# Sums of squares for the RMS norms of the later stages moved from the Pool engine to the vector engine, through one shared helper

A Trainium2 kernel in raw Bass, reviewed for correctness before it was run.

## The reference

~~~python
import jax, jax.numpy as jnp
from jax import lax
import numpy as np
D_MODEL = 1024
BATCH = 1
SEQ = 256
DEPTH = 2
A_HEADS = 4
A_HEAD_DIM = 128
D_A = A_HEADS * A_HEAD_DIM
CHUNK = 128
B_GROUPS = 4
D_B = D_MODEL - D_A
B_CONV = 3
D_IN_AB = 2 * D_A + 3 * D_B
D_RNN = D_MODEL
LRU_HEADS = 8
LRU_HEAD_DIM = D_RNN // LRU_HEADS
C_CONV = 4
LRU_C = 8.0
N_GROUPS = 4
EXPERTS_PER_GROUP = 8
N_EXPERTS = N_GROUPS * EXPERTS_PER_GROUP
TOP_K = 2
D_EXPERT = 512
MOE_BLOCK = 128
N_EVEN = (DEPTH + 1) // 2
N_ODD = DEPTH // 2
EPS = 1e-6
def rms_norm(x, g):
    xf = x.astype(jnp.float32)
    y = xf * lax.rsqrt(jnp.mean(jnp.square(xf), axis=-1, keepdims=True) + EPS)
    return y.astype(x.dtype) * g
def layer_norm(x, g):
    xf = x.astype(jnp.float32)
    mu = jnp.mean(xf, axis=-1, keepdims=True)
    var = jnp.mean(jnp.square(xf - mu), axis=-1, keepdims=True)
    return ((xf - mu) * lax.rsqrt(var + EPS)).astype(x.dtype) * g
def causal_conv(x, w):
    k_width = w.shape[0]
    t_len = x.shape[1]
    xp = jnp.pad(x, ((0, 0), (k_width - 1, 0), (0, 0)))
    y = xp[:, 0:t_len] * w[0]
    for k in range(1, k_width):
        y = y + xp[:, k:k + t_len] * w[k]
    return y
def mixer_ab(h, w_in, a_ln_g, a_ws, a_ws_b, b_conv_w, w_out):
    bsz, t_len, _ = h.shape
    z = h @ w_in
    u, v, gate_b, gate_c, xb = jnp.split(
        z, [D_A, 2 * D_A, 2 * D_A + D_B, 2 * D_A + 2 * D_B], axis=-1)
    u = jax.nn.gelu(u)
    v = layer_norm(jax.nn.gelu(v), a_ln_g)
    vc = v.reshape(bsz, t_len // CHUNK, CHUNK, A_HEADS, A_HEAD_DIM)
    causal = jnp.tril(jnp.ones((CHUNK, CHUNK), dtype=bool))
    ws = jnp.where(causal, a_ws, 0.0)
    mixed = jnp.einsum('hts,bcshd->bcthd', ws, vc) + a_ws_b.T[:, :, None]
    y_a = u * mixed.reshape(bsz, t_len, D_A)
    y_b = gate_b * causal_conv(gate_c * xb, b_conv_w)
    return jnp.concatenate([y_a, y_b], axis=-1) @ w_out
def mixer_rglru(h, w_in, conv_w, conv_b, w_a, b_a, w_x, b_x, lam, w_out):
    bsz, t_len, _ = h.shape
    gate, xr = jnp.split(h @ w_in, [D_RNN], axis=-1)
    gate = jax.nn.gelu(gate)
    xr = causal_conv(xr, conv_w) + conv_b
    xh = xr.reshape(bsz, t_len, LRU_HEADS, LRU_HEAD_DIM)
    r = jax.nn.sigmoid(jnp.einsum('bthi,hij->bthj', xh, w_a).reshape(bsz, t_len, D_RNN) + b_a)
    i = jax.nn.sigmoid(jnp.einsum('bthi,hij->bthj', xh, w_x).reshape(bsz, t_len, D_RNN) + b_x)
    log_a = (LRU_C * r.astype(jnp.float32)) * jax.nn.log_sigmoid(lam.astype(jnp.float32))
    a = jnp.exp(log_a)
    b = jnp.sqrt(-jnp.expm1(2.0 * log_a)) * (i * xr).astype(jnp.float32)
    def combine(left, right):
        a_l, b_l = left
        a_r, b_r = right
        return a_l * a_r, a_r * b_l + b_r
    _, hseq = lax.associative_scan(combine, (a, b), axis=1)
    return (gate * hseq.astype(h.dtype)) @ w_out
def hierarchical_moe(h, w_rg, b_rg, w_re, b_re, w_gate, w_up, w_down):
    bsz, t_len, d = h.shape
    n_tok = bsz * t_len
    xt = h.reshape(n_tok, d)
    g_logits = (xt @ w_rg + b_rg).astype(jnp.float32)
    g_idx = jnp.argmax(g_logits, axis=-1)
    g_prob = jnp.take_along_axis(jax.nn.softmax(g_logits, axis=-1), g_idx[:, None], axis=-1)
    e_logits = (xt @ w_re + b_re).astype(jnp.float32).reshape(n_tok, N_GROUPS, EXPERTS_PER_GROUP)
    e_sel = jnp.take_along_axis(e_logits, g_idx[:, None, None], axis=1)[:, 0]
    top_val, top_idx = lax.top_k(e_sel, TOP_K)
    gates = g_prob * jax.nn.softmax(top_val, axis=-1)
    expert_ids = g_idx[:, None].astype(jnp.int32) * EXPERTS_PER_GROUP + top_idx.astype(jnp.int32)
    n_slots = n_tok * TOP_K
    n_blocks = -(-n_slots // MOE_BLOCK) + N_EXPERTS
    flat_e = expert_ids.reshape(n_slots)
    flat_tok = jnp.repeat(jnp.arange(n_tok, dtype=jnp.int32), TOP_K)
    flat_g = gates.reshape(n_slots)
    order = jnp.argsort(flat_e)
    sorted_e = flat_e[order]
    counts = jnp.bincount(flat_e, length=N_EXPERTS)
    starts = jnp.cumsum(counts) - counts
    padded = (counts + MOE_BLOCK - 1) // MOE_BLOCK * MOE_BLOCK
    pad_ends = jnp.cumsum(padded)
    pad_starts = pad_ends - padded
    dest = pad_starts[sorted_e] + (jnp.arange(n_slots, dtype=jnp.int32) - starts[sorted_e])
    slot_tok = jnp.full((n_blocks * MOE_BLOCK,), n_tok, jnp.int32).at[dest].set(flat_tok[order])
    slot_g = jnp.zeros((n_blocks * MOE_BLOCK,), jnp.float32).at[dest].set(flat_g[order])
    block_e = jnp.minimum(
        jnp.searchsorted(pad_ends, jnp.arange(n_blocks, dtype=jnp.int32) * MOE_BLOCK, side='right'),
        N_EXPERTS - 1)
    x_pad = jnp.concatenate([xt, jnp.zeros((1, d), xt.dtype)], axis=0)
    def expert_block(args):
        tok_b, g_b, e = args
        xb = x_pad[tok_b]
        hid = jax.nn.silu(xb @ w_gate[e]) * (xb @ w_up[e])
        return (hid @ w_down[e]) * g_b[:, None].astype(xb.dtype)
    y = lax.map(expert_block, (slot_tok.reshape(n_blocks, MOE_BLOCK),
                               slot_g.reshape(n_blocks, MOE_BLOCK), block_e))
    out = jax.ops.segment_sum(y.reshape(-1, d), slot_tok, num_segments=n_tok + 1)[:n_tok]
    return out.reshape(bsz, t_len, d)
def first_inputs(seed: int = 0) -> dict:
    key = jax.random.key(seed)
    ks = jax.random.split(key, 26)
    def nrm(k, shape, scale):
        return jax.random.normal(k, shape, jnp.float32) * scale
    a8 = jax.random.uniform(ks[17], (N_ODD, D_RNN), jnp.float32, 0.9, 0.999)
    a_base = a8 ** (1.0 / LRU_C)
    c_lambda = jnp.log(a_base) - jnp.log1p(-a_base)
    return {
        "x": nrm(ks[0], (BATCH, SEQ, D_MODEL), 1.0),
        "norm_mix_g": 1.0 + nrm(ks[1], (DEPTH, D_MODEL), 0.05),
        "norm_ffn_g": 1.0 + nrm(ks[2], (DEPTH, D_MODEL), 0.05),
        "norm_final_g": 1.0 + nrm(ks[3], (D_MODEL,), 0.05),
        "ab_w_in": nrm(ks[4], (N_EVEN, D_MODEL, D_IN_AB), D_MODEL ** -0.5),
        "a_ln_g": 1.0 + nrm(ks[5], (N_EVEN, D_A), 0.05),
        "a_ws": nrm(ks[6], (N_EVEN, A_HEADS, CHUNK, CHUNK), CHUNK ** -0.5),
        "a_ws_b": 1.0 + nrm(ks[7], (N_EVEN, A_HEADS, CHUNK), 0.1),
        "b_conv_w": nrm(ks[8], (N_EVEN, B_CONV, D_B), B_CONV ** -0.5),
        "ab_w_out": nrm(ks[9], (N_EVEN, D_A + D_B, D_MODEL), (D_A + D_B) ** -0.5),
        "c_w_in": nrm(ks[10], (N_ODD, D_MODEL, 2 * D_RNN), D_MODEL ** -0.5),
        "c_conv_w": nrm(ks[11], (N_ODD, C_CONV, D_RNN), C_CONV ** -0.5),
        "c_conv_b": nrm(ks[12], (N_ODD, D_RNN), 0.01),
        "c_w_a": nrm(ks[13], (N_ODD, LRU_HEADS, LRU_HEAD_DIM, LRU_HEAD_DIM), LRU_HEAD_DIM ** -0.5),
        "c_b_a": nrm(ks[14], (N_ODD, D_RNN), 0.01),
        "c_w_x": nrm(ks[15], (N_ODD, LRU_HEADS, LRU_HEAD_DIM, LRU_HEAD_DIM), LRU_HEAD_DIM ** -0.5),
        "c_b_x": nrm(ks[16], (N_ODD, D_RNN), 0.01),
        "c_lambda": c_lambda,
        "c_w_out": nrm(ks[18], (N_ODD, D_RNN, D_MODEL), D_RNN ** -0.5),
        "moe_w_rg": nrm(ks[19], (DEPTH, D_MODEL, N_GROUPS), D_MODEL ** -0.5),
        "moe_b_rg": nrm(ks[20], (DEPTH, N_GROUPS), 0.01),
        "moe_w_re": nrm(ks[21], (DEPTH, D_MODEL, N_EXPERTS), D_MODEL ** -0.5),
        "moe_b_re": nrm(ks[22], (DEPTH, N_EXPERTS), 0.01),
        "moe_w_gate": nrm(ks[23], (DEPTH, N_EXPERTS, D_MODEL, D_EXPERT), D_MODEL ** -0.5),
        "moe_w_up": nrm(ks[24], (DEPTH, N_EXPERTS, D_MODEL, D_EXPERT), D_MODEL ** -0.5),
        "moe_w_down": nrm(ks[25], (DEPTH, N_EXPERTS, D_EXPERT, D_MODEL), D_EXPERT ** -0.5),
    }
def first_block(x, norm_mix_g, norm_ffn_g, norm_final_g,
              ab_w_in, a_ln_g, a_ws, a_ws_b, b_conv_w, ab_w_out,
              c_w_in, c_conv_w, c_conv_b, c_w_a, c_b_a, c_w_x, c_b_x, c_lambda, c_w_out,
              moe_w_rg, moe_b_rg, moe_w_re, moe_b_re, moe_w_gate, moe_w_up, moe_w_down):
    for layer in range(DEPTH):
        idx = layer // 2
        h = rms_norm(x, norm_mix_g[layer])
        if layer % 2 == 0:
            x = x + mixer_ab(h, ab_w_in[idx], a_ln_g[idx], a_ws[idx], a_ws_b[idx],
                             b_conv_w[idx], ab_w_out[idx])
        else:
            x = x + mixer_rglru(h, c_w_in[idx], c_conv_w[idx], c_conv_b[idx], c_w_a[idx],
                                c_b_a[idx], c_w_x[idx], c_b_x[idx], c_lambda[idx], c_w_out[idx])
        h = rms_norm(x, norm_ffn_g[layer])
        x = x + hierarchical_moe(h, moe_w_rg[layer], moe_b_rg[layer], moe_w_re[layer],
                                 moe_b_re[layer], moe_w_gate[layer], moe_w_up[layer],
                                 moe_w_down[layer])
    return rms_norm(x, norm_final_g)
POOL_WINDOWS = (2, 4, 8, 16)
POOL_GROUPS = len(POOL_WINDOWS)
POOL_GROUP_DIM = D_MODEL // 8
POOL_DIM = POOL_GROUPS * POOL_GROUP_DIM
POOL_WMAX = max(POOL_WINDOWS)
HEAD_DIM = 64
N_Q_HEADS = D_MODEL // 128
N_KV_HEADS = 2
GQA_GROUP = N_Q_HEADS // N_KV_HEADS
ATTN_DIM = N_Q_HEADS * HEAD_DIM
KV_DIM = N_KV_HEADS * HEAD_DIM
WINDOW = 128
BLOCK = 128
ROPE_THETA = 500000.0
ROT_DIM = HEAD_DIM // 4
N_BRANCHES = 2
IN_DIM = POOL_DIM + ATTN_DIM + 2 * KV_DIM + N_BRANCHES * D_MODEL
D_FF = 2816
def rmsnorm(x, g):
    xf = x.astype(jnp.float32)
    y = xf * lax.rsqrt(jnp.mean(xf * xf, axis=-1, keepdims=True) + EPS)
    return (y * g.astype(jnp.float32)).astype(x.dtype)
def swiglu(h, w_gu, w_down):
    g, u = jnp.split(h @ w_gu, 2, axis=-1)
    return (jax.nn.silu(g) * u) @ w_down
def pool_mixer(u, w_grp, scale):
    B, S, _ = u.shape
    uf = u.astype(jnp.float32)
    c = jnp.cumsum(uf, axis=1)
    c_pad = jnp.pad(c, ((0, 0), (POOL_WMAX, 0), (0, 0)))
    t = jnp.arange(S)
    outs = []
    for g, w in enumerate(POOL_WINDOWS):
        lo, hi = g * POOL_GROUP_DIM, (g + 1) * POOL_GROUP_DIM
        win_sum = c[:, :, lo:hi] - c_pad[:, POOL_WMAX - w:POOL_WMAX - w + S, lo:hi]
        count = jnp.minimum(t + 1, w).astype(jnp.float32)[None, :, None]
        outs.append(win_sum / count - uf[:, :, lo:hi])
    d = jnp.stack(outs, axis=2).astype(u.dtype)
    y = jnp.einsum('bsgc,gcd->bsgd', d, w_grp).reshape(B, S, POOL_DIM)
    return y * scale
def partial_rope(x, cos, sin):
    half = ROT_DIM // 2
    x1 = x[..., :half].astype(jnp.float32)
    x2 = x[..., half:ROT_DIM].astype(jnp.float32)
    c = cos[None, :, None, :]
    s = sin[None, :, None, :]
    rot = jnp.concatenate([x1 * c - x2 * s, x2 * c + x1 * s], axis=-1).astype(x.dtype)
    return jnp.concatenate([rot, x[..., ROT_DIM:]], axis=-1)
def swa_sink_attention(q, k, v, sinks):
    B, S = q.shape[0], q.shape[1]
    nb = S // BLOCK
    qb = q.reshape(B, nb, BLOCK, N_KV_HEADS, GQA_GROUP, HEAD_DIM)
    def with_prev(t):
        tb = t.reshape(B, nb, BLOCK, N_KV_HEADS, HEAD_DIM)
        prev = jnp.pad(tb[:, :-1], ((0, 0), (1, 0), (0, 0), (0, 0), (0, 0)))
        return jnp.concatenate([prev, tb], axis=2)
    kb, vb = with_prev(k), with_prev(v)
    s = jnp.einsum('bnqhgd,bnkhd->bnhgqk', qb, kb).astype(jnp.float32) * (HEAD_DIM ** -0.5)
    qi = jnp.arange(BLOCK)[:, None]
    ki = jnp.arange(2 * BLOCK)[None, :]
    diff = qi + BLOCK - ki
    band = (diff >= 0) & (diff < WINDOW)
    valid = (jnp.arange(nb)[:, None, None] > 0) | (ki[None] >= BLOCK)
    mask = band[None] & valid
    s = jnp.where(mask[None, :, None, None], s, -jnp.inf)
    sink = sinks.astype(jnp.float32).reshape(1, 1, N_KV_HEADS, GQA_GROUP, 1, 1)
    m = jnp.maximum(jnp.max(s, axis=-1, keepdims=True), sink)
    p = jnp.exp(s - m)
    denom = jnp.sum(p, axis=-1, keepdims=True) + jnp.exp(sink - m)
    p = (p / denom).astype(v.dtype)
    o = jnp.einsum('bnhgqk,bnkhd->bnqhgd', p, vb)
    return o.reshape(B, S, ATTN_DIM)
def second_inputs(seed: int = 0) -> dict:
    key = jax.random.key(seed)
    ks = jax.random.split(key, 17)
    f32 = jnp.float32
    def w(k, shape, fan_in):
        return jax.random.normal(k, shape, f32) * (fan_in ** -0.5)
    def gain(k, shape):
        return 1.0 + 0.05 * jax.random.normal(k, shape, f32)
    L = DEPTH
    return {
        "x": jax.random.normal(ks[0], (BATCH, SEQ, D_MODEL), f32),
        "ln_ffn1": gain(ks[1], (L, D_MODEL)),
        "w_ffn1_gu": w(ks[2], (L, D_MODEL, 2 * D_FF), D_MODEL),
        "w_ffn1_down": w(ks[3], (L, D_FF, D_MODEL), D_FF),
        "ln_mix": gain(ks[4], (L, D_MODEL)),
        "w_in": w(ks[5], (L, D_MODEL, IN_DIM), D_MODEL),
        "pool_w": w(ks[6], (L, POOL_GROUPS, POOL_GROUP_DIM, POOL_GROUP_DIM), POOL_GROUP_DIM),
        "pool_scale": 1.0 + 0.1 * jax.random.normal(ks[7], (L, POOL_DIM), f32),
        "w_pool_branch": w(ks[8], (L, POOL_DIM, D_MODEL), POOL_DIM),
        "q_norm": gain(ks[9], (L, HEAD_DIM)),
        "k_norm": gain(ks[10], (L, HEAD_DIM)),
        "sinks": 0.5 * jax.random.normal(ks[11], (L, N_Q_HEADS), f32),
        "w_attn_branch": w(ks[12], (L, ATTN_DIM, D_MODEL), ATTN_DIM),
        "w_out": w(ks[13], (L, D_MODEL, D_MODEL), D_MODEL),
        "ln_ffn2": gain(ks[14], (L, D_MODEL)),
        "w_ffn2_gu": w(ks[15], (L, D_MODEL, 2 * D_FF), D_MODEL),
        "w_ffn2_down": w(ks[16], (L, D_FF, D_MODEL), D_FF),
    }
def second_block(x, ln_ffn1, w_ffn1_gu, w_ffn1_down, ln_mix, w_in, pool_w, pool_scale,
              w_pool_branch, q_norm, k_norm, sinks, w_attn_branch, w_out,
              ln_ffn2, w_ffn2_gu, w_ffn2_down):
    B, S, _ = x.shape
    pos = jnp.arange(S, dtype=jnp.float32)
    inv_freq = ROPE_THETA ** (-jnp.arange(0, ROT_DIM, 2, dtype=jnp.float32) / ROT_DIM)
    ang = pos[:, None] * inv_freq[None, :]
    cos, sin = jnp.cos(ang), jnp.sin(ang)
    splits = [POOL_DIM, POOL_DIM + ATTN_DIM, POOL_DIM + ATTN_DIM + KV_DIM,
              POOL_DIM + ATTN_DIM + 2 * KV_DIM]
    for l in range(DEPTH):
        x = x + 0.5 * swiglu(rmsnorm(x, ln_ffn1[l]), w_ffn1_gu[l], w_ffn1_down[l])
        h = rmsnorm(x, ln_mix[l])
        z = h @ w_in[l]
        u_pool, q, k, v, gate_logits = jnp.split(z, splits, axis=-1)
        a = pool_mixer(u_pool, pool_w[l], pool_scale[l]) @ w_pool_branch[l]
        q = rmsnorm(q.reshape(B, S, N_Q_HEADS, HEAD_DIM), q_norm[l])
        k = rmsnorm(k.reshape(B, S, N_KV_HEADS, HEAD_DIM), k_norm[l])
        v = v.reshape(B, S, N_KV_HEADS, HEAD_DIM)
        q = partial_rope(q, cos, sin)
        k = partial_rope(k, cos, sin)
        b = swa_sink_attention(q, k, v, sinks[l]) @ w_attn_branch[l]
        g_pool, g_attn = jnp.split(jax.nn.sigmoid(gate_logits), N_BRANCHES, axis=-1)
        x = x + (g_pool * a + g_attn * b) @ w_out[l]
        x = x + 0.5 * swiglu(rmsnorm(x, ln_ffn2[l]), w_ffn2_gu[l], w_ffn2_down[l])
    return x
def setup_inputs(seed=0):
    out = dict(first_inputs(seed))
    for name, value in second_inputs(seed + 1).items():
        if name != "x":
            out[name + "_2"] = value
    return out
def reference(
    x, norm_mix_g, norm_ffn_g, norm_final_g, ab_w_in, a_ln_g, a_ws, a_ws_b, b_conv_w, ab_w_out,
    c_w_in, c_conv_w, c_conv_b, c_w_a, c_b_a, c_w_x, c_b_x, c_lambda, c_w_out, moe_w_rg,
    moe_b_rg, moe_w_re, moe_b_re, moe_w_gate, moe_w_up, moe_w_down, ln_ffn1_2, w_ffn1_gu_2,
    w_ffn1_down_2, ln_mix_2, w_in_2, pool_w_2, pool_scale_2, w_pool_branch_2, q_norm_2,
    k_norm_2, sinks_2, w_attn_branch_2, w_out_2, ln_ffn2_2, w_ffn2_gu_2, w_ffn2_down_2,
):
    x = first_block(
        x, norm_mix_g, norm_ffn_g, norm_final_g, ab_w_in, a_ln_g, a_ws, a_ws_b, b_conv_w,
        ab_w_out, c_w_in, c_conv_w, c_conv_b, c_w_a, c_b_a, c_w_x, c_b_x, c_lambda, c_w_out,
        moe_w_rg, moe_b_rg, moe_w_re, moe_b_re, moe_w_gate, moe_w_up, moe_w_down,
    )
    return second_block(
        x, ln_ffn1_2, w_ffn1_gu_2, w_ffn1_down_2, ln_mix_2, w_in_2, pool_w_2, pool_scale_2,
        w_pool_branch_2, q_norm_2, k_norm_2, sinks_2, w_attn_branch_2, w_out_2, ln_ffn2_2,
        w_ffn2_gu_2, w_ffn2_down_2,
    )
_drawn_inputs = setup_inputs
def setup_inputs(seed=0):
    import zlib
    import numpy as np
    out = dict(_drawn_inputs(seed))
    spreads = {}
    factors = {'c_b_a': 8.0,
     'c_b_x': 5.849,
     'moe_b_rg': 4.089,
     'q_norm_2': 8.0,
     'k_norm_2': 8.0,
     'sinks_2': 46.118}
    for name, (base, spread) in spreads.items():
        noise = np.random.default_rng([zlib.crc32(name.encode()), seed]).standard_normal(out[name].shape)
        drawn = base * np.exp(spread * noise) if base else spread * noise
        out[name] = __import__('jax').numpy.asarray(drawn.astype(out[name].dtype))
    for name, factor in factors.items():
        out[name] = (out[name] * factor).astype(out[name].dtype)
    return out
~~~

## The kernel before

This version passed the check below.

Parts that the change does not touch are left out, as marked.

~~~python
import numpy as np
import concourse.bass as bass
from concourse import mybir
from concourse.alu_op_type import AluOpType as ALU
F32 = mybir.dt.float32
I32 = mybir.dt.int32
BF16 = mybir.dt.bfloat16
F32R = mybir.dt.float32r
ACTF = mybir.ActivationFunctionType
X = mybir.AxisListType.X
P = 128
D = 1024
KD = D // P
T = 256
TT = T // P
EPS = 1e-6
D_A = 512
NA = D_A // P
N_GROUPS, PER_GROUP = 4, 8
N_EXP = N_GROUPS * PER_GROUP
D_EXP = 512
FE = D_EXP // P
CAP = 32
QUAD = P // CAP
QUADS = N_EXP // QUAD
D_FF = 2816
GF = 2
N_GRP = D_FF // P // GF
HD = 64
N_Q, N_KV = 8, 2
N_HEADS = N_Q + N_KV
WINDOWS = (2, 4, 8, 16)
EDGE = max(WINDOWS)
ROT = HD // 4
HALF_ROT = ROT // 2
NEG = -1e30
RING = 6
CHUNK = 256
RING_F = KD * CHUNK
EXP_F = KD * D_EXP
WORK_F = 8320
SCRATCH_F = 10080
def constant_table():
    i = np.arange(P)
    parts = [("ident", np.eye(P)), ("ones", np.ones((P, P))), ("mean", np.full((P, P), 1.0 / D))]
    parts.append(("causal", (i[None, :] <= i[:, None]) * 1.0))
    parts.append(("before", (i[:, None] < i[None, :]) * 1.0))
    parts.append(("eps", np.full((P, 1), EPS)))
    parts.append(("iota", np.tile(np.arange(CAP, dtype=np.float64), (P, 1))))
    parts.append(("rank_g", np.tile(N_GROUPS - np.arange(N_GROUPS), (P, 1))))
    parts.append(("rank_e", np.tile(N_EXP - np.arange(N_EXP), (P, 1))))
# ... lines 52 to 57 left out
    parts.append(("rcount", np.tile(cnt.reshape(1, -1), (P, 1))))
# ... lines 59 to 112 left out
class Signal:
    def __init__(self, nc, name, known, step=1):
        self.sem, self.step, self.n = nc.alloc_semaphore(name), step, 0
# ... lines 116 to 130 left out
def build(nc, a, out, known):
    G, V, S, TE = nc.gpsimd, nc.vector, nc.scalar, nc.tensor
    PE, ACT, DVE, POOL, SP = (Waiting(e) for e in (nc.tensor, nc.scalar, nc.vector, nc.gpsimd, nc.sync))
# ... lines 134 to 143 left out
    vec = signal("vec")
    pooled = signal("pooled")
    consts_loaded, small_loaded, rows_loaded = (signal(n, 16) for n in ("consts_loaded", "small_loaded", "rows_loaded"))
    x_loaded = [signal(f"x{i}_loaded", 16) for i in range(2)]
# ... lines 148 to 166 left out
    xflat, _ = place("xT", KD * T)
    hflat, _ = place("hT", KD * T)
    xT, hT = k_view(xflat, T), k_view(hflat, T)
    work, work_at = place("work", WORK_F)
    rinv, _ = place("rinv", T + 8)
# ... lines 172 to 194 left out
    ps = nc.alloc_psum_tensor("ps", [P, 8, 512], F32)
    bank = [ps[:, b, :] for b in range(8)]
    again_done = {(l, tag): (nc.alloc_semaphore(f"pe_{tag}{l}"), nc.alloc_semaphore(f"act_{tag}{l}"),
                             nc.alloc_semaphore(f"dve_{tag}{l}"),
                             [nc.alloc_semaphore(f"matrix{s}_{tag}{l}") for s in range(RING)],
                             nc.alloc_semaphore(f"shift_{tag}{l}"))
                  for l in range(2) for tag in ("more", "rest")}
    turns = nc.alloc_semaphore("turns")
# ... lines 203 to 209 left out
    PAD_B = 2
# ... lines 211 to 215 left out
    PAD_C = 3
# ... lines 217 to 233 left out
    NORM_F = 7168
    square_sum, final_sum = work[:, NORM_F:NORM_F + 2 * T], work[:, NORM_F + 2 * T:NORM_F + 3 * T]
    root, mean_of = work[:, NORM_F + 3 * T:NORM_F + 4 * T + TT], work[:, NORM_F + 3 * T:NORM_F + 4 * T]
    rinv_squared = final_sum
# ... lines 238 to 240 left out
    U, L = N_HEADS, T + EDGE
# ... lines 242 to 254 left out
    p1 = wk(N_Q * 2 * P)
    sq = of_tokens(p1)
    prob = [wk(N_Q * P).rearrange("p (h k) -> p h k", h=N_Q), p1.rearrange("p (h k) -> p h k", h=N_Q)]
    poolT, poolY, oT = (k_view(wk(4 * T), T) for _ in range(3))
# ... lines 259 to 262 left out
    y_halves = [k_view(place(f"y_{h}", KD * T, F32R, work_at + 4 * j * KD * T)[0], T) for j, h in enumerate(("hi", "lo"))]
    ms = small_q[:, 0:TT * U].rearrange("p (a u) -> p a u", a=TT)
    stat = small_q[:, TT * U:TT * U + 64]
    rt = [small_q[:, 104 + i * TT * U * HALF_ROT:104 + (i + 1) * TT * U * HALF_ROT].rearrange(
# ... lines 267 to 273 left out
    AS_LOADED = [key for key, _, split in chunks if key in [("lru", 8 + c) for c in range(4)] and not split]
# ... lines 275 to 285 left out
    STAGES = ["ab", "moe0", "lru", "moe1", "f10", "m0", "f20", "f11", "m1", "f21"]
    LATER = STAGES[4:]
    AS_COLUMNS = ("ab", "m0", "m1")
    ROUTED = {"moe0": 0, "moe1": 1}
    before = dict(zip(STAGES, ["in"] + STAGES))
    GAIN = {"ab": small_of("norm_mix_g", 0, KD), "moe0": small_of("norm_ffn_g", 0, KD),
            "lru": small_of("norm_mix_g", KD, KD), "moe1": small_of("norm_ffn_g", KD, KD)}
    for l in range(2):
        GAIN[f"f1{l}"] = small_of("ln_ffn1_2", l * KD, KD)
        GAIN[f"m{l}"] = small_of("ln_mix_2", l * KD, KD)
        GAIN[f"f2{l}"] = small_of("ln_ffn2_2", l * KD, KD)
    GAIN["f10"] = both[0]
    FINAL = small_of("norm_final_g")
    def after_of(s):
        return STAGES[STAGES.index(s) + 1] if s != STAGES[-1] else None
    halves_free = {"ab": None, "lru": None, "f10": None,
                   "m0": (("f10", "u", N_GRP - 1), 1), "f20": (("m0", 12), 1), "f11": (("f20", "u", N_GRP - 1), 1),
                   "m1": (("f11", "u", N_GRP - 1), 1), "f21": (("m1", 12), 1)}
    hT_free = {"lru": (products, "h_tok", "moe0", 3),
               "f10": (products, "h_tok", "moe1", 3)}
    def x_event(s, q):
        p = before[s]
        if p == "in":
            return (x_loaded[q // 2],)
# ... lines 310 to 312 left out
    def seq(ins, *event):
        ins.then_inc(vec.up(*event), 1)
        DVE.e.wait_ge(vec.sem, vec.n)
        DVE.seen[vec.name] = vec.n
    def pool_seq(ins, *event):
        ins.then_inc(pooled.up(*event), 1)
        POOL.e.wait_ge(pooled.sem, pooled.n)
    def pair(ap, q):
        return ap[:, 2 * q:2 * q + 2, :]
    def two(b):
        return b.rearrange("p (f t) -> p f t", f=2)
    EXTRA = [((2, 3), (4, 5), (0, 1)), ((4, 5), (0, 1), (2, 3))]
    N_MATRIX = 2 * QUADS * RING
    LAST_PAIR = 2 * QUADS - 1
    def places(l):
# ... lines 328 to 330 left out
        for n in range(N_MATRIX):
            if len(taken) == N_MATRIX:
                break
            if taken[n] not in spare or len(taken) <= N_MATRIX - 9:
                taken.append(taken[n])
        last, after = {}, []
# ... lines 337 to 340 left out
    PLACES = [places(l) for l in range(2)]
    def matrix_event(l, pr, s):
        ring, i = PLACES[l][0][pr * RING + s]
        at = {"a": 0, "b": 3, "x": 6}[ring] + i
        return (expert_ring + extra)[at], (matrix_loaded + extra_loaded)[at]
    FURTHER = [expert_ring[0:3] + expert_ring[4:6] + [extra[EXTRA[l][1][0] // 2]] for l in range(2)]
    def read_by(l, n):
        pr, s = divmod(n, RING)
        return ("gu", l, pr, s // 2) if s < 4 else ("down", l, pr)
    def last_of(l, *where):
        return read_by(l, PLACES[l][2][where])
    PT_BANK = (0, 1, 4, 5, 6, 7)
    BRANCH_BANK = ((2, 3, 0, 1), (4, 5, 6, 7))
    def pe_program(_):
        emptied = [()] * 8
        def claim(b, *by):
            if emptied[b]:
                PE.wait_ge(*emptied[b])
            emptied[b] = by
        def triple(o, w, x, start, stop, **kw):
            mm(o, w[0], x[0], start=start, stop=False, **kw)
            mm(o, w[0], x[1], start=False, stop=False, **kw)
            return mm(o, w[1], x[0], start=False, stop=stop, **kw)
        def square_mean(s, b):
            claim(b, acted, "rms", s)
            PE.wait_ge(vec if s in ("ab", "lru") else pooled, "ss", s)
            mm(bank[b][:, 0:T], C("mean"), square_sum[:, 0:T], start=True, stop=False)
            ins = mm(bank[b][:, 0:T], C("mean"), square_sum[:, T:2 * T], start=False, stop=True)
            if s in AS_COLUMNS:
                for tt in range(TT):
                    for j in range(2):
                        ins = mm(bank[b][:, T + tt:T + tt + 1], square_sum[:, j * T + tt * P:j * T + (tt + 1) * P],
                                 C("mean")[:, 0:1], start=j == 0, stop=j == 1)
            if s == "f10":
                PE.wait_ge(vec, "final_sum")
                ins = mm(bank[b][:, T:2 * T], C("mean"), final_sum, start=True, stop=True)
            ins.then_inc(products.up("ms", s), 1)
        def tile_products(key, b, ready, x=h_halves, ks=range(KD)):
            w = weights(key)
            for f in range(2):
                PE.wait_ge(remainder, key, f)
                for n, k in enumerate(ks):
                    PE.wait_ge(*ready(k))
                    ins = triple(bank[b][:, f * T:(f + 1) * T], [v[:, f, k, :] for v in w],
                                 [v[:, k, :] for v in x], n == 0, n == KD - 1)
                ins.then_inc(products.up(key, f), 1)
        def token_products(key, b, s):
            w = weights(key)
            PE.wait_ge(remainder, key, 1)
            for tt in range(TT):
                for k in range(KD):
# ... lines 392 to 426 left out
        def sums_of_tokens(s, q):
            if q == 2:
                for tt in range(TT):
                    claim(5 * tt, acted, "rms", s, tt)
                PE.wait_ge(pooled, "ss", s)
            else:
                PE.wait_ge(acted, "sq", s, 3)
            x = k_view(square_sum, T) if q == 2 else pair(squares_of_moe, 3)
            for tt in range(TT):
                for j in range(2):
                    ins = mm(bank[5 * tt][:, 0:1], x[:, j, tt * P:(tt + 1) * P], C("mean")[:, 0:1],
                             start=q == 2 and j == 0, stop=q == 3 and j == 1)
                if q == 3:
                    ins.then_inc(products.up("ms", s, tt), 1)
        def ab():
            for j in range(2):
# ... lines 443 to 500 left out
        def moe(l):
# ... lines 502 to 511 left out
            b7 = bank[7]
            mm(b7[:, 0:N_EXP], C("before"), chosen[:, 0, :], start=True, stop=True)
            mm(b7[:, N_EXP:2 * N_EXP], C("ones"), chosen[:, 0, :], start=True, stop=False)
            mm(b7[:, N_EXP:2 * N_EXP], C("before"), chosen[:, 1, :], start=False, stop=True)
            mm(b7[:, 2 * N_EXP:3 * N_EXP], C("ones"), chosen[:, 0, :], start=True, stop=False)
            mm(b7[:, 2 * N_EXP:3 * N_EXP], C("ones"), chosen[:, 1, :], start=False, stop=True).then_inc(
# ... lines 518 to 646 left out
        def ffn(s):
# ... lines 648 to 654 left out
            def down(g):
# ... lines 656 to 663 left out
                for n, (f, k) in enumerate(steps):
# ... lines 665 to 667 left out
                    if last and n % 4 == 3:
                        ins.then_inc(products.up(key, "q", n // 4), 1)
                    elif not last and k == KD - 1:
                        ins.then_inc(products.up(key, f), 1)
            gate_up_of(0)
# ... lines 673 to 680 left out
        def mix(l):
            s = f"m{l}"
            for j in range(13):
# ... lines 684 to 714 left out
                if j == 11:
                    PE.wait_ge(dense_loaded[place_of[s, "pool_w"]], s, "pool_w")
                    wp = k_view(slot((s, "pool_w"))[:, 0:4 * P], P)
                    PE.wait_ge(pooled, "pool", s)
                    for b in range(2):
                        claim(b, vec, "poolY", s, 2 * b + 1)
# ... lines 721 to 784 left out
    def act_program(_):
# ... lines 786 to 791 left out
        def hi(key, halves=(0, 1)):
            ACT.wait_ge(dense_loaded[place_of[key]], *key)
            for f in halves:
                if turn[key] >= 2:
                    ACT.wait_ge(products, *used(halved[turn[key] - 2], f))
                if key[0] in ("lru", "f10"):
                    ACT.wait_ge(products, *last_of(0 if key[0] == "lru" else 1, "b", turn[key] % 2))
                S.copy(half_of(key, f, 0), tile_of(slot(key), key, f)).then_inc(rounded.up(key, f), 1)
        def square_for_tokens(s, q):
            if q == 0:
                table(ACTF.Sqrt)
            ACT.wait_ge(*x_event(s, q))
            S.activation(pair(squares_of_moe, q), pair(xT, q), ACTF.Square).then_inc(acted.up("sq", s, q), 1)
        def gained(s, q):
            ACT.wait_ge(*x_event(s, q))
            if s == "lru":
                ACT.wait_ge(products, *last_of(0, "b", 2))
            elif s == "f10":
                ACT.wait_ge(products, *last_of(1, "b", 2))
                ACT.wait_ge(vec, "gain_both")
# ... lines 812 to 816 left out
        def squares(s):
            if s in hT_free:
                ACT.wait_ge(*hT_free[s])
            elif s != "ab":
                ACT.wait_ge(products, "ms", before[s])
            for q in range(4):
                S.activation(pair(hT, q), pair(xT, q), ACTF.Square).then_inc(acted.up("sq", s, q), 1)
        def rms_later(s, b):
            ACT.wait_ge(products, "ms", s)
            n = T + TT if s in AS_COLUMNS else T
            S.activation(root[:, 0:n], bank[b][:, 0:n], ACTF.Sqrt, bias=C("eps")).then_inc(acted.up("rms", s), 1)
# ... lines 828 to 940 left out
        def moe(l):
            s = f"moe{l}"
            for tt in range(TT):
                ACT.wait_ge(products, "ms", s, tt)
                S.activation(root[:, T + tt:T + tt + 1], bank[5 * tt][:, 0:1], ACTF.Sqrt, bias=C("eps")).then_inc(
                    acted.up("rms", s, tt), 1)
# ... lines 947 to 968 left out
        def quad(l, qd):
# ... lines 970 to 982 left out
            if qd == QUADS - 1:
                hi(("f10", "g", 0) if l else ("lru", 0))
            ACT.wait_ge(products, "down", l, 2 * qd + 1)
            S.copy(y_slots[:, 0:512], bank[6]).then_inc(acted.up("y", l, qd), 1)
# ... lines 987 to 1007 left out
        def ffn(s):
            if s == "f10":
                for q in range(4):
                    gained(s, q)
# ... lines 1012 to 1021 left out
            for n in range(N_GRP):
                if n:
                    hi((s, "d", n - 1))
                else:
                    hi((s, "g", 1))
                    rms_later(s, 3)
                    hi((s, "u", 1))
                    if s == "f10":
                        rms_final()
                silu(n)
# ... lines 1032 to 1065 left out
        def mix(l):
            s = f"m{l}"
            hi((s, 1))
            for j in range(13):
# ... lines 1070 to 1083 left out
                if j == 3:
                    ACT.wait_ge(acted, "qkv", s, 2)
                    S.activation(sq.rearrange("p a u c -> p (a u) c"), qk.rearrange("p a u c -> p (a u) c"),
                                 ACTF.Square).then_inc(acted.up("qk_sq", s), 1)
                    mf = ms.rearrange("p a u -> p (a u)")
                    ACT.wait_ge(vec, "qk_ms", s)
                    S.activation(mf, mf, ACTF.Sqrt).then_inc(acted.up("qk_rms", s), 1)
# ... lines 1091 to 1112 left out
        ab()
        for l in range(2):
            moe(l)
            if l == 0:
                lru()
        for l in range(2):
            ffn(f"f1{l}")
            mix(l)
            ffn(f"f2{l}")
    def dve_program(_):
        def lo(key, halves=(0, 1)):
            for f in halves:
                DVE.wait_ge(rounded, key, f)
                V.tensor_tensor(half_of(key, f, 1), tile_of(slot(key), key, f), half_of(key, f, 0).bitcast(F32),
                                ALU.subtract).then_inc(remainder.up(key, f), 1)
        def lo_pair(event, halves, src, q):
            DVE.wait_ge(rounded, *event)
            V.tensor_tensor(pair(halves[1], q), pair(src, q), pair(halves[0], q).bitcast(F32),
                            ALU.subtract).then_inc(remainder.up(*event), 1)
        def less(s, q):
            for k in (2 * q, 2 * q + 1):
                DVE.wait_ge(rounded, "h", s, k)
                DVE.wait_ge(*x_event(s, q))
                V.scalar_tensor_tensor(h_halves[1][:, k, :], xT[:, k, :], GAIN[s][:, k:k + 1], h_halves[0][:, k, :].bitcast(F32),
                                       ALU.mult, ALU.subtract).then_inc(remainder.up("h", s, k), 1)
        def reciprocal_later(s):
            DVE.wait_ge(acted, "rms", s)
            n = T + TT if s in AS_COLUMNS else T
            seq(V.reciprocal(root_inverse[:, 0:n], root[:, 0:n]), "rinv", s)
        def add_to_x(s, q, b, scale):
            if s == "f10":
                DVE.wait_ge(vec, "x_final", 2 * q + 1)
            xs_ = xflat[:, q * 2 * T:(q + 1) * 2 * T]
            V.scalar_tensor_tensor(xs_, bank[b], scale, xs_, ALU.mult, ALU.add).then_inc(vec.up("x", s, q), 1)
        def project(s, first, ahead, scale):
            for j in range(4):
                if j < len(ahead):
                    lo(ahead[j])
                DVE.wait_ge(products, (s, first + j), 1)
                add_to_x(s, j, 1 + j, scale)
                if after_of(s) in LATER:
                    less(after_of(s), j)
                else:
                    for k in (2 * j, 2 * j + 1):
                        DVE.wait_ge(vec, "x", s, j)
                        V.tensor_scalar(hT[:, k, :], xT[:, k, :], GAIN[after_of(s)][:, k:k + 1], None, ALU.mult).then_inc(
                            vec.up("h", after_of(s), k), 1)
        def entry():
            V.memset(zeros[:, :], 0.0).then_inc(vec.up("zeros"), 1)
            DVE.wait_ge(small_loaded)
            V.tensor_tensor(both[0], FINAL, small_of("ln_ffn1_2", 0, KD), ALU.mult).then_inc(vec.up("gain_both"), 1)
            V.tensor_tensor(both[1], FINAL, FINAL, ALU.mult).then_inc(vec.up("gain_squared"), 1)
            lambdas()
        def ab():
            lo(("ab", 0))
            for q in range(4):
                less("ab", q)
            lo(("ab", 1))
            DVE.wait_ge(acted, "sq", "ab", 1)
            seq(V.tensor_tensor(square_sum, hflat[:, 0:2 * T], hflat[:, 2 * T:4 * T], ALU.add))
            for q in (2, 3):
                DVE.wait_ge(acted, "sq", "ab", q)
                seq(V.tensor_tensor(square_sum, square_sum, hflat[:, 2 * q * T:2 * (q + 1) * T], ALU.add),
                    *(("ss", "ab") if q == 3 else ()))
            V.memset(ab_gx[:, :, 0:PAD_B], 0.0).then_inc(vec.up("edge"), 1)
            lo(("ab", 2))
            reciprocal_later("ab")
            seq(V.tensor_tensor(rinv_squared, rinv, rinv, ALU.mult))
            lo(("ab", 3))
            DVE.wait_ge(consts_loaded)
            DVE.wait_ge(ws_loaded)
            for h in range(NA):
                V.tensor_tensor(ws_rows[:, h, :], ws_rows[:, h, :], C("causal"), ALU.mult).then_inc(vec.up("ws", h), 1)
            sums, less_mean, std, less_std = (ab_stat[:, i:i + 2] for i in (0, 4, 8, 10))
            for j, b in enumerate((3, 4)):
                DVE.wait_ge(products, ("ab", 2 + j), 1)
                V.tensor_tensor(pair(ab_y, j), two(bank[b]), over_tiles(rinv), ALU.mult).then_inc(vec.up("us", j), 1)
                lo(("ab", 4 + j))
                if j == 0:
                    DVE.wait_ge(acted, "v", 1)
                    parts = ab_stat[:, 0:4].rearrange("p (a j) -> p a j", j=2)
                    seq(V.tensor_tensor(less_mean, parts[:, :, 0], parts[:, :, 1], ALU.add))
                    seq(V.tensor_scalar(less_mean, less_mean, -1.0 / D_A, None, ALU.mult), "less_mean")
            for j, b in enumerate((5, 6)):
                DVE.wait_ge(products, ("ab", 4 + j), 1)
                seq(V.tensor_tensor(pair(ab_acc, j), two(bank[b]), over_tiles(rinv_squared), ALU.mult), "gc", j)
                if j == 0:
                    DVE.wait_ge(acted, "var")
                    seq(V.tensor_scalar(std, ab_stat[:, 6:8], 1.0 / D_A, EPS, ALU.mult, ALU.add), "var")
# ... lines 1202 to 1240 left out
            seq(V.tensor_tensor(s, s, lam, ALU.min), "lam")
        def decay():
            lam = small_of("c_lambda")
            y, s, s2, pol = (lru_cst[:, n, :] for n in range(1, 5))
            DVE.wait_ge(acted, "lam")
            seq(V.tensor_scalar(s, y, 2.0, None, ALU.add))
            seq(V.reciprocal(s, s))
            seq(V.tensor_tensor(s, s, y, ALU.mult))
            seq(V.tensor_tensor(s2, s, s, ALU.mult))
            terms = 9
            seq(V.tensor_scalar(pol, s2, 1.0 / (2 * terms + 1), 1.0 / (2 * terms - 1), ALU.mult, ALU.add))
            for n in range(terms - 2, -1, -1):
                seq(V.tensor_tensor(pol, pol, s2, ALU.mult))
                seq(V.tensor_scalar(pol, pol, 1.0 / (2 * n + 1), None, ALU.add))
            seq(V.tensor_tensor(pol, pol, s, ALU.mult))
            seq(V.tensor_scalar(s, lam, 0.0, None, ALU.min))
            seq(V.scalar_tensor_tensor(pol, pol, -2.0, s, ALU.mult, ALU.add))
            seq(V.tensor_scalar(lru_cst[:, 0, :], pol, 4.0, None, ALU.mult))
            seq(V.tensor_scalar(lru_cst[:, 1, :], pol, -4.0, None, ALU.mult))
            seq(V.tensor_scalar(lru_cst[:, 4, :], small_of("c_b_a"), 0.5, None, ALU.mult))
            seq(V.tensor_scalar(lru_cst[:, 5, :], small_of("c_b_x"), 0.5, None, ALU.mult), "half_b")
        def lru():
            for q in range(4):
                less("lru", q)
            lo(("lru", 1))
            DVE.wait_ge(acted, "sq", "lru", 1)
            seq(V.tensor_tensor(square_sum, hflat[:, 0:2 * T], hflat[:, 2 * T:4 * T], ALU.add))
            for q in (2, 3):
                DVE.wait_ge(acted, "sq", "lru", q)
                seq(V.tensor_tensor(square_sum, square_sum, hflat[:, 2 * q * T:2 * (q + 1) * T], ALU.add),
                    *(("ss", "lru") if q == 3 else ()))
            lo(("lru", 2))
            seq(V.memset(lru_pad[:, :, 0:PAD_C], 0.0), "pad")
            reciprocal_later("lru")
            def scaled_input(j):
                DVE.wait_ge(products, ("lru", j), 1)
                seq(V.tensor_tensor(lru_pad[:, 2 * j:2 * j + 2, PAD_C:], two(bank[(0, 1, 2, 0)[j]]), over_tiles(rinv), ALU.mult),
                    "xr_in", j)
            def convolve(j):
                DVE.wait_ge(acted, "tap", j)
                for tap in (1, 2, 3):
                    for c in (2 * j, 2 * j + 1):
                        if tap > 1:
                            DVE.wait_ge(vec, "conv", tap - 1, c)
                        V.scalar_tensor_tensor(lru_xr[:, c, :], lru_pad[:, c, tap:tap + T], small_of("c_conv_w", tap * KD + c, 1),
                                               lru_xr[:, c, :], ALU.mult, ALU.add).then_inc(
                                                   vec.up(*(("xr", c) if tap == 3 else ("conv", tap, c))), 1)
            def factors(g):
                DVE.wait_ge(acted, "tanh", g, 1)
                DVE.wait_ge(vec, "xr", 2 * g + 1)
                V.scalar_tensor_tensor(pair(lru_bx, g), pair(lru_bx, g), 1.0, pair(lru_xr, g), ALU.add, ALU.mult).then_inc(
                    vec.up("input", g), 1)
            def more_factors(g):
                DVE.wait_ge(acted, "ra_squared", g)
                V.scalar_tensor_tensor(pair(hT, g), pair(lru_xr, g), 1.0, pair(hT, g), ALU.add, ALU.mult).then_inc(
                    vec.up("factor", g), 1)
# ... lines 1297 to 1415 left out
        def quad(l, qd):
# ... lines 1417 to 1442 left out
            if qd == QUADS - 1:
                lo(("f10", "g", 0) if l else ("lru", 0))
            DVE.wait_ge(products, "down", l, 2 * qd + 1)
            if qd:
# ... lines 1447 to 1486 left out
        def final_squares():
            DVE.wait_ge(vec, "gain_squared")
            for k in range(KD):
                DVE.wait_ge(acted, "sq", "f10", k // 2)
                g = both[1][:, k:k + 1]
                if k:
# ... lines 1493 to 1496 left out
        def mean_final():
            DVE.wait_ge(acted, "rms", "f10")
            seq(V.reciprocal(rinv_final, root[:, 0:T]))
            seq(V.tensor_tensor(rinv, rinv_final, rinv_final, ALU.mult))
            seq(V.tensor_tensor(mean_of, rinv, bank[3][:, T:2 * T], ALU.mult), "mean_of")
        def scale_final():
            DVE.wait_ge(acted, "rms_final")
            seq(V.reciprocal(rinv, mean_of))
            seq(V.tensor_tensor(rinv, rinv, rinv_final, ALU.mult), "rinv", "f10")
        def x_final():
            for k in range(KD):
                V.scalar_tensor_tensor(xT[:, k, :], xT[:, k, :], FINAL[:, k:k + 1], rinv_final, ALU.mult, ALU.mult).then_inc(
                    vec.up("x_final", k), 1)
        def ffn(s):
            if s == "f10":
                for q in range(4):
                    less(s, q)
            lo((s, "u", 0))
            def scaled(kind, n):
                b, to = 2 * (n % 2) + (kind == "up"), (silu_f if kind == "gate" else hid_f)[n % 2]
                DVE.wait_ge(products, (s, kind[0], n), 1)
                if n >= 2:
                    DVE.wait_ge(vec, "hid", s, n - 2)
                    DVE.wait_ge(rounded, "hid", s, n - 2)
                    DVE.wait_ge(remainder, "hid", s, n - 2)
                V.tensor_tensor(two(to), two(bank[b]), over_tiles(rinv), ALU.mult).then_inc(vec.up(kind, s, n), 1)
            def hidden(n):
                DVE.wait_ge(acted, "silu", s, n)
                DVE.wait_ge(vec, "up", s, n)
                V.tensor_tensor(hid_f[n % 2], silu_f[n % 2], hid_f[n % 2], ALU.mult).then_inc(vec.up("hid", s, n), 1)
                DVE.wait_ge(rounded, "hid", s, n)
                DVE.wait_ge(vec, "hid", s, n)
                V.tensor_tensor(hid_halves[n % 2][1], hid_f[n % 2], hid_halves[n % 2][0].bitcast(F32),
                                ALU.subtract).then_inc(remainder.up("hid", s, n), 1)
            for n in range(N_GRP):
                if n:
                    lo((s, "d", n - 1))
                else:
                    lo((s, "g", 1))
                    if s == "f10":
                        final_squares()
                        mean_final()
                        lo((s, "u", 1))
                        scale_final()
                    else:
                        reciprocal_later(s)
                scaled("gate", n)
                if n and n + 1 < N_GRP:
                    lo((s, "g", n + 1))
                scaled("up", n)
                if n == 0 and s != "f10":
                    lo((s, "u", 1))
                hidden(n)
                if n and n + 1 < N_GRP:
                    lo((s, "u", n + 1))
                if s == "f10" and n == 1:
                    x_final()
            key = (s, "d", N_GRP - 1)
            lo(key)
            if s != "f21":
                after = STAGES[STAGES.index(s) + 1]
                lo((after, 0) if after[0] == "m" else (after, "g", 0))
            for q in range(4):
                DVE.wait_ge(products, key, "q", q)
# ... lines 1561 to 1565 left out
        def head_norm(s):
            l = int(s[1])
            qf, sf = qk.rearrange("p a u c -> p (a u) c"), sq.rearrange("p a u c -> p (a u) c")
            mf = ms.rearrange("p a u -> p (a u)")
            DVE.wait_ge(acted, "qk_sq", s)
            seq(V.tensor_reduce(mf, sf, X, ALU.add))
# ... lines 1572 to 1609 left out
            sink = small_of("sinks_2", l * N_Q, N_Q)
            seq(V.tensor_tensor(mx, mx, sink, ALU.max))
            seq(V.tensor_scalar(nm, mx, -1.0, None, ALU.mult))
            seq(V.tensor_tensor(sk, sink, mx, ALU.subtract), "max", s, blk)
            yield
            DVE.wait_ge(acted, "exp", s, blk)
            seq(V.tensor_tensor(sm, sm, sk, ALU.add))
            seq(V.reciprocal(sm, sm))
            seq(V.tensor_tensor(pb, pb, sm.unsqueeze(2).to_broadcast([P, N_Q, w]), ALU.mult), "prob", s, blk)
        def merge(s, br, i):
            b, k0 = BRANCH_BANK[br][i], 2 * i
            DVE.wait_ge(products, "branch", s, br, i)
            DVE.wait_ge(acted, "sig", s, 12)
            dst = merged[:, k0:k0 + 2, :] if br == 0 else sig[:, 8 + k0:8 + k0 + 2, :]
            seq(V.scalar_tensor_tensor(dst, sig[:, br * 8 + k0:br * 8 + k0 + 2, :], 1.0, two(bank[b]), ALU.add, ALU.mult),
                "merge", s, br, i)
            if br == 1:
                m = merged[:, k0:k0 + 2, :]
                V.tensor_tensor(m, m, dst, ALU.add).then_inc(vec.up("merged", s, i), 1)
                lo_pair(("merged", s, i), y_halves, merged, i)
        def mix(l):
            s = f"m{l}"
            lo((s, 1))
            heads_parts, past, own = head_norm(s), softmax(s, 1), softmax(s, 0)
            for j in range(13):
                if j + 2 < 13:
                    lo((s, j + 2))
                if j == 12:
                    next(own)
                if j == 1:
                    reciprocal_later(s)
                elif 3 <= j < 5:
                    b = 6 + j % 2
                    DVE.wait_ge(products, (s, j), 1)
                    DVE.wait_ge(pooled, "edges", s)
                    V.tensor_tensor(uT[:, 2 * (j - 3):2 * (j - 3) + 2, EDGE:], two(bank[b]), over_tiles(rinv), ALU.mult).then_inc(
                        vec.up("u", s, j), 1)
                elif j >= 5:
                    b, c = 6 + j % 2, 2 * (j - 5)
                    DVE.wait_ge(products, (s, j), 1)
                    V.tensor_tensor(sig[:, c:c + 2, :], two(bank[b]), over_tiles(rinv), ALU.mult).then_inc(
                        vec.up("scaled", s, j), 1)
                if 3 <= j < 6:
                    next(heads_parts)
                    if j == 4:
                        next(heads_parts)
                elif 8 <= j < 11:
                    next(past, None)
                elif j == 11:
                    next(own)
                if j == 11:
# ... lines 1661 to 1663 left out
                                        small_of("pool_scale_2", l * 4 + g, 1), None, ALU.mult).then_inc(vec.up("poolY", s, g), 1)
            next(own, None)
            for i in (0, 1):
                merge(s, 0, i)
            for b in (1, 3, 5):
                DVE.wait_ge(products, "pT", s, b)
                V.tensor_copy(pT[:, 4 * b * P:4 * (b + 1) * P], bank[PT_BANK[b]]).then_inc(vec.up("pT", s, b), 1)
            for i in (2, 3):
                merge(s, 0, i)
            lo((s, 13))
            lo((s, 14))
            for i in range(4):
                merge(s, 1, i)
            project(s, 13, [(s, 15), (s, 16), (f"f2{l}", "g", 0)], 0.5)
        entry()
        ab()
        for l in range(2):
            moe(l)
            if l == 0:
                lru()
        for l in range(2):
            ffn(f"f1{l}")
            mix(l)
            ffn(f"f2{l}")
    def pool_program(_):
        def sums(s):
            q = [hflat[:, i * 2 * T:(i + 1) * 2 * T] for i in range(4)]
            POOL.wait_ge(acted, "sq", s, 1)
            if s != "f10":
                POOL.wait_ge(products, "ms", before[s])
            pool_seq(G.tensor_tensor(square_sum, q[0], q[1], ALU.add))
            for i in (2, 3):
                POOL.wait_ge(acted, "sq", s, i)
                pool_seq(G.tensor_tensor(square_sum, square_sum, q[i], ALU.add), *(("ss", s) if i == 3 else ()))
        def pools(s):
            if s == "m1":
                POOL.wait_ge(vec, "merged", "m0", 3)
            for buf in (uT, s2, s4):
                ins = G.memset(buf[:, :, 0:EDGE], 0.0)
            pool_seq(ins, "edges", s)
            POOL.wait_ge(vec, "u", s, 4)
            src, dst = uT, s2
            for n, w in enumerate(WINDOWS):
                sh = w // 2
                pool_seq(G.tensor_tensor(dst[:, n:, EDGE:L], src[:, n:, EDGE:L], src[:, n:, EDGE - sh:L - sh], ALU.add))
                G.tensor_scalar(poolT[:, n, EDGE:], dst[:, n, 2 * EDGE:L], 1.0 / w, None, ALU.mult)
                pool_seq(G.tensor_tensor(poolT[:, n, 0:EDGE], dst[:, n, EDGE:2 * EDGE],
                                         C("rcount")[:, n * EDGE:(n + 1) * EDGE], ALU.mult))
                pool_seq(G.tensor_tensor(poolT[:, n, :], poolT[:, n, :], uT[:, n, EDGE:L], ALU.subtract),
                         *(("pool", s) if n == 3 else ()))
                src, dst = dst, (s4 if dst is s2 else s2)
        def first_sums(s):
            q = [work[:, 2048 + i * 2 * T:2048 + (i + 1) * 2 * T] for i in range(3)]
            POOL.wait_ge(acted, "sq", s, 1)
            pool_seq(G.tensor_tensor(square_sum, q[0], q[1], ALU.add))
            POOL.wait_ge(acted, "sq", s, 2)
            pool_seq(G.tensor_tensor(square_sum, square_sum, q[2], ALU.add), "ss", s)
        for s in ROUTED:
            first_sums(s)
        for s in LATER:
            sums(s)
            if s[0] == "m":
                pools(s)
    def sp_program(_):
        sync = nc.sync
        def load(dst, src, s):
            sync.dma_start(dst, src).then_inc(s.up(), 16)
        def dense_load(n):
            key = order[n]
            if n >= RING:
                old = order[n - RING]
                if old in splits:
                    SP.wait_ge(remainder, old, 1)
                elif old in AS_LOADED:
                    SP.wait_ge(products, old, 1)
                elif old[0] == "lru":
                    SP.wait_ge(products, "gate", 3, 1)
                elif old[1] == "pool_w":
                    SP.wait_ge(products, "poolY", old[0])
                else:
                    SP.wait_ge(products, "branch", old[0], 0 if old[1] == "wp" else 1, 2 * old[2] + 1)
            s = dense_loaded[n % RING]
            s.n += 16
            sync.dma_start(dense_ring[n % RING], a["dense"][n]).then_inc(s.sem, 16)
            s.at[key] = s.n
        def matrix_source(l, pr, s):
# ... lines 1750 to 1760 left out
        def experts(l, first, last):
            for n in range(first, last):
# ... lines 1763 to 1774 left out
                elif old != 1 and n != N_MATRIX - 1:
                    if old is not None:
                        SP.wait_ge(products, *read_by(l, old))
                    matrix(l, n // RING, n % RING)
# ... lines 1779 to 1858 left out
WEIGHTS = ["moe_w_gate", "moe_w_up", "moe_w_down"]
# ... lines 1860 to 1885 left out
def make(arrays, new_core):
    values = {}
    for _ in range(2):
        nc = new_core()
        aps = {n: nc.dram_tensor("in_" + n, v.shape, mybir.dt.from_np(v.dtype), kind="ExternalInput").ap()
               for n, v in arrays.items()}
        out = nc.dram_tensor("out", (P, KD * T), F32, kind="ExternalOutput").ap()
# ... lines 1893 to 1902 left out
~~~

## The change

The kernel adds up the squared activations of each stage before the tensor engine takes their mean. For `ab` and `lru` the vector engine did this, and for the later FFN and mixer stages Pool did. The change puts the addition in one helper, `sum_squares`, and calls it on the vector engine for all eight unrouted stages, so `square_mean` waits on `vec` alone. Pool keeps the routed stages' `first_sums` and the window pooling in `pools`.

~~~diff
--- before.py
+++ after.py
@@ -362,9 +362,9 @@
             mm(o, w[0], x[1], start=False, stop=False, **kw)
             return mm(o, w[1], x[0], start=False, stop=stop, **kw)
         def square_mean(s, b):
             claim(b, acted, "rms", s)
-            PE.wait_ge(vec if s in ("ab", "lru") else pooled, "ss", s)
+            PE.wait_ge(vec, "ss", s)
             mm(bank[b][:, 0:T], C("mean"), square_sum[:, 0:T], start=True, stop=False)
             ins = mm(bank[b][:, 0:T], C("mean"), square_sum[:, T:2 * T], start=False, stop=True)
             if s in AS_COLUMNS:
                 for tt in range(TT):
@@ -1134,8 +1134,17 @@
                 DVE.wait_ge(rounded, "h", s, k)
                 DVE.wait_ge(*x_event(s, q))
                 V.scalar_tensor_tensor(h_halves[1][:, k, :], xT[:, k, :], GAIN[s][:, k:k + 1], h_halves[0][:, k, :].bitcast(F32),
                                        ALU.mult, ALU.subtract).then_inc(remainder.up("h", s, k), 1)
+        def sum_squares(s):
+            DVE.wait_ge(acted, "sq", s, 1)
+            if s not in ("ab", "lru", "f10"):
+                DVE.wait_ge(products, "ms", before[s])
+            seq(V.tensor_tensor(square_sum, hflat[:, 0:2 * T], hflat[:, 2 * T:4 * T], ALU.add))
+            for q in (2, 3):
+                DVE.wait_ge(acted, "sq", s, q)
+                seq(V.tensor_tensor(square_sum, square_sum, hflat[:, 2 * q * T:2 * (q + 1) * T], ALU.add),
+                    *(("ss", s) if q == 3 else ()))
         def reciprocal_later(s):
             DVE.wait_ge(acted, "rms", s)
             n = T + TT if s in AS_COLUMNS else T
             seq(V.reciprocal(root_inverse[:, 0:n], root[:, 0:n]), "rinv", s)
@@ -1167,14 +1176,9 @@
             lo(("ab", 0))
             for q in range(4):
                 less("ab", q)
             lo(("ab", 1))
-            DVE.wait_ge(acted, "sq", "ab", 1)
-            seq(V.tensor_tensor(square_sum, hflat[:, 0:2 * T], hflat[:, 2 * T:4 * T], ALU.add))
-            for q in (2, 3):
-                DVE.wait_ge(acted, "sq", "ab", q)
-                seq(V.tensor_tensor(square_sum, square_sum, hflat[:, 2 * q * T:2 * (q + 1) * T], ALU.add),
-                    *(("ss", "ab") if q == 3 else ()))
+            sum_squares("ab")
             V.memset(ab_gx[:, :, 0:PAD_B], 0.0).then_inc(vec.up("edge"), 1)
             lo(("ab", 2))
             reciprocal_later("ab")
             seq(V.tensor_tensor(rinv_squared, rinv, rinv, ALU.mult))
@@ -1262,14 +1266,9 @@
         def lru():
             for q in range(4):
                 less("lru", q)
             lo(("lru", 1))
-            DVE.wait_ge(acted, "sq", "lru", 1)
-            seq(V.tensor_tensor(square_sum, hflat[:, 0:2 * T], hflat[:, 2 * T:4 * T], ALU.add))
-            for q in (2, 3):
-                DVE.wait_ge(acted, "sq", "lru", q)
-                seq(V.tensor_tensor(square_sum, square_sum, hflat[:, 2 * q * T:2 * (q + 1) * T], ALU.add),
-                    *(("ss", "lru") if q == 3 else ()))
+            sum_squares("lru")
             lo(("lru", 2))
             seq(V.memset(lru_pad[:, :, 0:PAD_C], 0.0), "pad")
             reciprocal_later("lru")
             def scaled_input(j):
@@ -1531,8 +1530,9 @@
             for n in range(N_GRP):
                 if n:
                     lo((s, "d", n - 1))
                 else:
+                    sum_squares(s)
                     lo((s, "g", 1))
                     if s == "f10":
                         final_squares()
                         mean_final()
@@ -1631,8 +1631,10 @@
             s = f"m{l}"
             lo((s, 1))
             heads_parts, past, own = head_norm(s), softmax(s, 1), softmax(s, 0)
             for j in range(13):
+                if j == 0:
+                    sum_squares(s)
                 if j + 2 < 13:
                     lo((s, j + 2))
                 if j == 12:
                     next(own)
@@ -1685,17 +1687,8 @@
             ffn(f"f1{l}")
             mix(l)
             ffn(f"f2{l}")
     def pool_program(_):
-        def sums(s):
-            q = [hflat[:, i * 2 * T:(i + 1) * 2 * T] for i in range(4)]
-            POOL.wait_ge(acted, "sq", s, 1)
-            if s != "f10":
-                POOL.wait_ge(products, "ms", before[s])
-            pool_seq(G.tensor_tensor(square_sum, q[0], q[1], ALU.add))
-            for i in (2, 3):
-                POOL.wait_ge(acted, "sq", s, i)
-                pool_seq(G.tensor_tensor(square_sum, square_sum, q[i], ALU.add), *(("ss", s) if i == 3 else ()))
         def pools(s):
             if s == "m1":
                 POOL.wait_ge(vec, "merged", "m0", 3)
             for buf in (uT, s2, s4):
@@ -1720,9 +1713,8 @@
             pool_seq(G.tensor_tensor(square_sum, square_sum, q[2], ALU.add), "ss", s)
         for s in ROUTED:
             first_sums(s)
         for s in LATER:
-            sums(s)
             if s[0] == "m":
                 pools(s)
     def sp_program(_):
         sync = nc.sync
~~~

## The check

The check is the build for the chip, then a run in the instruction-level simulator with its race detector on. The run must end, and the outputs must be finite and agree with the reference within bounds. The ways it can end:

A. it passes
B. a data race: two accesses to the same memory (SBUF, PSUM or DRAM) that nothing orders, a PSUM bank conflict among them
C. a semaphore race: a wait that different increments can meet, or an increment or clear that is not ordered with a wait and can change what the wait sees
D. deadlock or hang: instructions wait on each other for ever, whether the build finds the cycle, the simulator stops, or the run times out
E. NaN or inf turns up in an output or on the way
F. wrong values: finite, but they differ from the reference by more than the check allows
G. a read of memory that was never written or still holds another tile's data, or an access out of bounds
H. the build refuses the kernel: no space, an operand or instruction that the hardware rules do not allow, or a check of the builder such as low-precision accumulation
I. the chip stops the program with an error

## The review, before the run

**What Pool's program becomes.** This is the riskiest place. Before the change, Pool ran `sums("f10")` and `sums("m0")` before `pools("m0")`. It also ran `sums("f20")`, `sums("f11")` and `sums("m1")` before `pools("m1")`. Each of these held Pool at `POOL.wait_ge(acted, "sq", s, i)`. ACT raises that event only after `x_event(s, q)`, so Pool could not run ahead of the stage.

After the change the loop over `LATER` does nothing for `f10`. Pool's stream goes from `pool_seq(..., "ss", s)` of `first_sums("moe1")` straight into `pools("m0")`. Its first instructions are `ins = G.memset(buf[:, :, 0:EDGE], 0.0)` for `uT`, `s2` and `s4`. The only wait in front of them is under `if s == "m1"`. The wait on `vec, "u", s, 4` comes after the memsets.

So the m0 memsets can start once `ss` of moe1 is done, while moe1's router, its 96 expert matrices (`N_MATRIX = 2 * QUADS * RING`) and all of f10 are still to come. The Trainium skill's big-picture page says that engines run their own streams and meet only at semaphores. No semaphore is left here.

**Is that memory in use then?** The placement lines are not shown, so this is worked from sizes.
- Three buffers of 4 × (256 + 16) floats are 3264 floats per partition. The memset touches 12 stripes of 16.
- The skill's SBUF page gives about 208 KiB usable, or 53248 floats.
- `xT`, `hT`, `work`, the six dense slots and six expert matrices of 4096 take 4096 + 8320 + 12288 + 24576 = 49280. About 3900 are left for constants, gains and router weights.
- The 10080 floats of scratch cannot be separate as well, so scratch must share space, most plausibly with expert ring "a". Ring "b" matches the weight halves and `h_halves`, by the `last_of(..., "b", ...)` waits.
- If the pooling buffers are in `work` instead, moe1 uses that too (`squares_of_moe` and probably its token and slot buffers).

Either way the Pool writes meet expert DMAs, PE reads or MoE intermediates with no order between them. Data written later would also refill the edges that must stay zero until the window sums.

For m1 the surviving wait `POOL.wait_ge(vec, "merged", "m0", 3)` covers only the mixer of layer 0. It does not cover `lo_pair`'s later read of `merged`, or f20 and f11.

**`square_sum`.** DVE writes it and PE reads it. `PE.wait_ge(vec, "ss", s)` orders the read after the write, and `DVE.wait_ge(products, "ms", before[s])` orders the next write after the read. f10 skips that wait as Pool did; DVE reaches f10 after moe1's results, which depend on moe1's mean. Safe.

**`hT`.** ACT writes the squares and DVE reads after `acted "sq"` 1, 2 and 3. The next `squares` waits for `products "ms"`, which follows `ss`, or, for `lru` and `f10`, for `products "h_tok"` of the MoE stage before. Safe.

**Counts.** Three `seq` increments move from `pooled` to `vec` per stage. Values come from event names through `up`, so later thresholds shift together. No shown wait still asks `pooled` for `ss` of a later stage; the routed stages still signal it from `first_sums`. Safe.

**Deadlock.** In `ffn`, `sum_squares` precedes `lo((s, "g", 1))`, but `g,0` and `u,0` are already split. In `mix` it precedes `lo((s, 2))`, and keys 0 and 1 are split. ACT's squares need x and the earlier mean, not those later remainders. No cycle found in the shown code.

**Numerics and operands.** The adds have the same order, shapes and fp32 dtype as before. All operands are SBUF tensors over all partitions. `seq` orders the dependent adds on DVE. No PSUM bank changes owner.

**Least trusted place:** the edge memsets at the head of `pools("m0")`, whose ordering came only from the removed `sums`.

Chances: A 9%, B 79%, C 1%, D 3%, E 1%, F 5%, G 1%, H 1%, I 0%.

Forecast: B

## The result

The version failed with a data race.

~~~text
RaceCondition: Single-core race (core 0)
READ(expert_ring_a_63) without proper synchronization with prior op WRITE(scratch_75) which is Pool instruction #10, but this READ is only synchronized with Pool instructions through #9.
Prior Instruction I-19894 :  PL Memset wait:S[pooled]>=4 out=[dt.float32@scratch_75_set+2560:[[10080, 128], [272, 4], [1, 16]]] mode=Const constant=0 
Current Instruction I-3781 :  PE Matmult out=[dt.float32@ps_set+263168:[[4096, 32], [1, 256]]] in=[dt.float32@expert_ring_a_63_set+4608:[[12288, 128], [1, 256]], dt.float32@work_53_set+2208:[[8320, 128], [1, 32]]] start_tensor_calc=False stop_tensor_calc=False tile_size=(128, 32) tile_position=(0, 64) 
~~~

## The repair

A later version passed the same check. Against the failing version:

~~~diff
--- before.py
+++ after.py
@@ -1683,18 +1683,19 @@
             moe(l)
             if l == 0:
                 lru()
         for l in range(2):
             ffn(f"f1{l}")
             mix(l)
             ffn(f"f2{l}")
     def pool_program(_):
         def pools(s):
+            POOL.wait_ge(vec, "ss", s)
             if s == "m1":
                 POOL.wait_ge(vec, "merged", "m0", 3)
             for buf in (uT, s2, s4):
                 ins = G.memset(buf[:, :, 0:EDGE], 0.0)
             pool_seq(ins, "edges", s)
             POOL.wait_ge(vec, "u", s, 4)
             src, dst = uT, s2
             for n, w in enumerate(WINDOWS):
                 sh = w // 2
~~~

## Why

**The lines at fault.** The change deletes `sums` from `pool_program` and the call `sums(s)` from the loop over `LATER`. The window pooling in `pools` stays on Pool. In the failing version its body began with an `if s == "m1"` wait, then `ins = G.memset(buf[:, :, 0:EDGE], 0.0)` for `uT`, `s2` and `s4`. For m0 no wait on another engine stands between the last add of `first_sums("moe1")` and those memsets.

In the version before, `sums("f10")` and `sums("m0")` came first. `sums("m0")` held Pool at `POOL.wait_ge(acted, "sq", s, i)` and `POOL.wait_ge(products, "ms", before[s])`. Those waits protected more than `square_sum`: they also kept the edge memsets out of the expert phase.

**How the message arises.**
- The memset waits on `S[pooled]>=4`. `first_sums` runs for two routed stages with two `pool_seq` increments each, which makes 4. The wait is the one that `pool_seq` left after the last add of moe1.
- A memset of m1 would come after 13 more increments: one for the edges and three for each of four windows. The pattern `[272, 4], [1, 16]` fits four groups of `L` = 272 with `EDGE` = 16. This is therefore the head of `pools("m0")`, most likely the `uT` memset, the first to follow that wait.
- The reader is a PE matmul with 32 columns from `work` at tile position (0, 64), whose 256-column operand comes from `expert_ring_a_63`. Offsets count elements: `ps_set+263168` is 64 × 4096 + 1024, that is partition 64 and bank 2. The read at 4608 then starts 512 elements into the second 4096-element matrix of ring a.
- The tool says that this read is ordered only through Pool instruction #9, and the memset is #10. PE waits for `ss` of a routed stage, which Pool raises on its last add. Having waited only for moe0's `ss`, PE would lie at least two Pool adds further back, so the read belongs to moe1.

Scratch thus shares bytes with expert ring a, and nothing orders the memset against moe1's expert products.

**The repair.** One line, `POOL.wait_ge(vec, "ss", s)`, stands at the head of `pools`. For m0, DVE raises that event in `mix`, after `ffn("f10")` in its own stream, and the last loop of `ffn` waits for f10's down products at `DVE.wait_ge(products, key, "q", q)`. PE issues those after moe1's expert matmuls, and they complete in order. The memset therefore follows every expert read, and with them the loads that those reads waited for.

This is a real ordering edge, no weaker than the one the deleted `sums` gave, so it cures the fault. It closes no cycle: DVE runs `sum_squares(s)` at trip j = 0 of `mix` and first waits for `pooled, "edges"` at j = 3.

Nothing else was altered. `sum_squares` on DVE and `PE.wait_ge(vec, "ss", s)` in `square_mean` stayed as they were and passed.

**Not settled.** The placement of scratch over the ring is not printed, so the exact shared bytes cannot be worked out. Whether the matrix was loaded before the memset is not shown. Whether m1 would also have raced, with only its `merged` wait, was not run.

## On a chip

It would be a real hazard on a chip: the Trainium skill's big-picture page says that engines run their own instruction streams and synchronise only through semaphores, so Pool can zero 16-element stripes of an expert matrix before PE reads it, or lose its zero edges to a later load. Which of these would happen depends on timing that no run shows.

## The review in hindsight

The review was right, in both cause and letter. The deciding step was to ask what Pool still runs once `sums` is gone, and to find that "The only wait in front of them is under `if s == "m1"`". It then inferred from the SBUF budget that scratch probably lies over expert ring "a", which the message confirms.

It left `work` open as an alternative place for the pooling buffers; the run shows the one that the message names in scratch. Its remarks on m1 and on refilled edges remain untested, since the run stopped at the first conflict.

## What to carry to other kernels

When work moves from one engine to another, list every wait that leaves the old engine's stream, and ask which later instructions there were ordered only by those waits. A wait written for one buffer may also hold back writes to another buffer that shares memory with an earlier stage. Instructions without input data, such as memsets, deserve the first look, because no data dependency delays them. If one has lost its cover, give it an explicit wait, and check that the awaited event comes after the last earlier use of the memory it writes; in the repair an event of its own stage did, for the expert reads.
